# Transformer layer mixing grouped-query attention, a bidirectional linear recurrence and an MLP

A Trainium2 kernel in Tile, and a series of changes to it. Each change is traced through the code, then its result is given.

The kernel keeps activations with features on partitions and splits many fp32 operands into a rounded float32r half and a remainder, so that a few TensorE matmuls per product recover most of the precision. A first phase normalises the input, projects it, and sends q, k, v, gate and recurrence results to DRAM scratch. A second phase loads the sample keys and values into `kv_s`; `guard` finds each query's largest score, and `values` forms scores with two matmuls into a PSUM tile, applies `AF.Exp` and accumulates the value products. Output projection and MLP follow. Python generators interleave the stages in program order, and semaphores generated from the tracked reads and writes of each tile order the engines and DMA queues.

## The inputs

The reference program's inputs, by name, type and shape:

~~~text
x_prompt: float32 [1, 256, 1024]
x_sample: float32 [1, 2048, 1024]
norm_mix_g: float32 [1, 1024]
w_in: float32 [1, 1024, 1792]
q_norm_g: float32 [1, 64]
k_norm_g: float32 [1, 64]
conv_w: float32 [1, 4, 512]
conv_b: float32 [1, 512]
lru_wa: float32 [1, 2, 8, 64, 64]
lru_ba: float32 [1, 2, 512]
lru_wx: float32 [1, 2, 8, 64, 64]
lru_bx: float32 [1, 2, 512]
lru_lambda: float32 [1, 2, 512]
w_out: float32 [1, 1024, 1024]
norm_mlp_g: float32 [1, 1024]
w_up: float32 [1, 1024, 4096]
w_down: float32 [1, 4096, 1024]
norm_final_g: float32 [1024]
~~~

## The kernel

This version passes the check below. Parts that the changes do not touch are left out, as marked.

~~~python
import itertools
import math
from contextlib import ExitStack
import numpy as np
import concourse.bass as bass
import concourse.tile as tile
from concourse import mybir
from concourse._compat import with_exitstack
from concourse.masks import make_identity
F32 = mybir.dt.float32
FR = mybir.dt.float32r
AF = mybir.ActivationFunctionType
ALU = mybir.AluOpType
AX = mybir.AxisListType
PSUM = bass.MemoryType.PSUM
P = 128
D = 1024
KC = D // P
SEQ = 256
DEC = 2048
T = SEQ + DEC
NT = 512
EPS = 1e-6
NFF = 32
G = 4
NG = NFF // G
NORM_AT = 9
EVERY = 5
LRU_EVERY = 1
EVAC = 300
ORDER_S = [6, 0, 2, 7, 13, 12, 8, 4, 1, 3, 11, 5, 9, 10]
ORDER_T = [4, 5, 0, 6, 1, 10, 8, 2, 11, 7, 3, 12, 9, 13]
AHEAD = [4, 3, 3]
WBUFS = [3, 3, 3]
POOL_SUB = 3
PA_AT = [1, 1]
PA_END = 12
SWAP16 = [(i + 16) % 32 for i in range(32)]
V_GMIX, V_GMLP, V_GFIN = 0, 8, 16
V_QG, V_QGS, V_KG, V_KGS = 24, 25, 26, 27
V_CW, V_CB = 28, 44
V_BA, V_BX, V_LAM = 48, 56, 64
NV = 72
def f32(ap):
    return ap.bitcast(F32)
class Ticks:
    def __init__(self):
        self.active = []
    def spawn(self, g):
        self.active.append(g)
        return g
    def tick(self):
        for g in list(self.active):
            if next(g, self) is self:
                self.active.remove(g)
    def drain(self):
        while self.active:
            self.tick()
@with_exitstack
def trunk(ctx, tc, xT, w_in, w_out, w_up, w_down, vecs, wa, wx, cos, sin, outT):
# ... lines 61 to 69 left out
    store = nc.sync.dma_start
    def loadr(out, src):
        load(f32(out), src)
    ticks = Ticks()
    tick, spawn = ticks.tick, ticks.spawn
    const = ctx.enter_context(tc.tile_pool(name="const", bufs=1))
    dram = ctx.enter_context(tc.tile_pool(name="dram", bufs=1, space=bass.MemoryType.DRAM))
    def dtile(shape, name):
        return dram.tile(shape, F32, name=name, tag=name)
    def ctile(shape, name, dt=F32):
        return const.tile(shape, dt, name=name, tag=name)
    vec = ctile([P, NV], "vec")
    load(vec, vecs)
    def vcol(i):
        return vec[:, i:i + 1]
# ... lines 85 to 99 left out
    class WStream:
        def __init__(self, pool, srcs, saved, ahead, bufs, copy, sub):
            self.pool, self.srcs, self.ahead, self.copy, self.sub = pool, srcs, ahead, copy, sub
            self.saved = saved
            self.bufs = dict(zip(("wf", "wh", "wl"), bufs))
            self.at = [0, 0, 0]
            self.f, self.h, self.l = {}, {}, {}
            self.kept = {}
        def _tile(self, tag, dt, i):
            return self.pool.tile([P, 512], dt, tag=tag, name=f"{tag}_{i}", bufs=self.bufs[tag])
        def load(self, end):
            while self.at[0] < end:
                i = self.at[0]
                hi, _, first = self.saved[i]
                if first or hi is None:
                    self.f[i] = self._tile("wf", F32, i)
                    load(self.f[i], self.srcs[i])
                self.at[0] += 1
# ... lines 118 to 144 left out
        def __getitem__(self, ik):
            i, k = ik
            s = slice(P * k, P * k + P)
            return self.h[i][:, s], self.l[i][:, s]
    def faster(g, every):
        for i, _ in enumerate(g):
            if i % (every + 1) != every:
                yield
    def evac(dst, src):
        with tc.high_priority(offset=EVAC):
            act(dst, src, AF.Copy)
    def halves(src):
        return [src[:, 0:512], src[:, 512:1024]]
    def mm3(ps, wh, wl, xh, xl, first, last):
        mm(ps, wh, xh, start=first, stop=False)
        mm(ps, wh, xl, start=False, stop=False)
        mm(ps, wl, xh, start=False, stop=last)
    def rsqrt_newton(ps, r, w, mul):
        act(r, ps, AF.Abs_reciprocal_sqrt, bias=eps)
        mul(w, r, r, op=ALU.mult)
        stt(out=w, in0=ps, scalar=EPS, in1=w, op0=ALU.add, op1=ALU.mult)
        stt(out=r, in0=w, scalar=3.0, in1=r, op0=ALU.subtract, op1=ALU.mult)
# ... lines 167 to 190 left out
    wp = ctx.enter_context(tc.tile_pool(name="w", bufs=1))
    ws = WStream(wp, srcs, saved, AHEAD, WBUFS, lambda i: nc.vector.tensor_copy if i < n1 else nc.scalar.copy,
                 lambda i: gtt if n1 <= i < n1 + nb and i % POOL_SUB else tt)
    ps_m = ctx.enter_context(tc.tile_pool(name="psm", bufs=1, space=PSUM))
    banks = [itertools.cycle(("m0", "m1", "m2"))]
    def mm_tile(name):
        return ps_m.tile([P, NT], F32, tag=next(banks[0]), name=name)
# ... lines 198 to 205 left out
    right = ctx.enter_context(ExitStack())
    def load_keys(r, k1, k2, o, n):
        for k, i in ((k1[0:64], 0), (k1[64:128], 1), (k2[0:64], 0)):
            loadr(k[:, :, o:o + n], k_d[r][i, :, o:o + n].rearrange("(a p) n -> p a n", a=2))
    def load_cat(r, t0, n, up):
        cat = []
        for i in range(4):
            c4 = up.tile([P, G, n], FR, tag=f"u{i % 2}", name=f"cat{i}")
            src = a_d[r][:, i] if i < 2 else r_d["p" if r == "p" else "s"][:, i - 2, :, t0:t0 + n]
            loadr(c4, src.rearrange("c p n -> p c n"))
            cat.append(c4)
        return cat
    with ExitStack() as c1:
        hp = c1.enter_context(tc.tile_pool(name="h1", bufs=2))
        cp = c1.enter_context(tc.tile_pool(name="c1", bufs=1))
        xs_ = right.enter_context(ExitStack())
        xp = xs_.enter_context(tc.tile_pool(name="x1", bufs=KC, side="right"))
        sb = c1.enter_context(tc.tile_pool(name="s1", bufs=1))
        sl = c1.enter_context(tc.tile_pool(name="sl1", bufs=2))
        lr = c1.enter_context(tc.tile_pool(name="lru", bufs=1))
        ps_a = c1.enter_context(tc.tile_pool(name="psa1", bufs=1, space=PSUM))
        ps_g = c1.enter_context(tc.tile_pool(name="psg1", bufs=3, space=PSUM))
        ones_h = cp.tile([P, P], F32, name="ones_h")
# ... lines 229 to 231 left out
        def load_x(t0, n, tag):
            xs = []
            for k in range(KC):
                x = xp.tile([P, NT], F32, tag=tag, name="x")
                load(x[:, :n], xT[k * P:(k + 1) * P, t0:t0 + n])
                xs.append(x)
            return xs
        def norm1(xs, n):
            ps = ps_a.tile([P, 2, NT], F32, tag="st", name="ps_n")
# ... lines 241 to 248 left out
            r = sb.tile([P, NT], F32, tag="acc", name="r1")
            w = sb.tile([P, NT], F32, tag="sq", name="w1")
# ... lines 251 to 259 left out
        def norm1_split(xs, n, out, r=None):
# ... lines 261 to 263 left out
            hh = hp.tile([P, KC, NT], FR, tag="hh", name="hh")
            hl = hp.tile([P, KC, NT], FR, tag="hl", name="hl")
# ... lines 266 to 273 left out
        def norm_acc(xs, n, ps):
            acc = sb.tile([P, NT], F32, tag="acc", name="acc")
            for k in range(KC):
# ... lines 277 to 279 left out
                else:
                    s = sb.tile([P, NT], F32, tag="sq", name="sq")
                    act(s[:, :n], x[:, :n], AF.Square)
                    gtt(acc[:, :n], acc[:, :n], s[:, :n], op=ALU.add)
                if k % 2:
                    yield
            mm(ps[:, 0, :n], ones_d, acc[:, :n], start=True, stop=True)
        sets = [0, 1]
        xs_p = load_x(0, SEQ, "xa")
        ws.load(AHEAD[0])
        h_p = []
        def enter_p():
            r = yield from norm1(xs_p, SEQ)
            yield from norm1_split(xs_p, SEQ, h_p, r)
        for _ in enter_p():
            pass
        CUT = 1022
# ... lines 297 to 301 left out
        ts(lt[0], lam, -1.0, None, op0=ALU.mult)
        tt(lt[1], lt[0], lam, op=ALU.max)
        act(lt[1], lt[1], AF.Exp, scale=-1.0 / 16)
        for _ in range(4):
            tt(lt[1], lt[1], lt[1], op=ALU.mult)
        ts(lt[2], lt[1], 2.0, None, op0=ALU.add)
        nc.vector.reciprocal(lt[2], lt[2])
        tt(lt[1], lt[1], lt[2], op=ALU.mult)
        tt(lt[2], lt[1], lt[1], op=ALU.mult)
# ... lines 311 to 314 left out
        tt(lt[3], lt[3], lt[1], op=ALU.mult)
        ts(lt[4], lt[0], 0.0, None, op0=ALU.max)
        stt(out=lt[4], in0=lt[3], scalar=2.0, in1=lt[4], op0=ALU.mult, op1=ALU.add)
        ts(hrate, lt[4], -4.0, None, op0=ALU.mult)
# ... lines 319 to 325 left out
        def load_gates(c):
            wgf = sl.tile([P, 512], F32, tag="gz", name="wgf", bufs=2).rearrange("p (g d n) -> p g d n", g=2, d=2)
            nc.vector.memset(wgf, 0.0)
            for g, src in enumerate((wa, wx)):
                for b in range(2):
                    store(wgf[64 * b:64 * b + 64, g, :, 64 * b:64 * b + 64],
                          src[:, 2 * c + b].rearrange("d i o -> i d o"))
            wgh = cp.tile([P, 2, 2, P], FR, tag="wgh", name="wgh", bufs=2)
            act(wgh, wgf, AF.Copy)
            wgl = cp.tile([P, 2, 2, P], FR, tag="wgl", name="wgl", bufs=2)
            tt(wgl, wgf, f32(wgh), op=ALU.subtract)
            return wgh, wgl
        def project(i, h, n):
            ps = mm_tile("ps_in")
            for k in range(KC):
                mm3(ps[:, :n], *ws[2 * i + k // 4, k % 4], h[0][:, k, :n], h[1][:, k, :n], k == 0, k == KC - 1)
                if k == 3:
                    tick()
            tick()
            return ps
        def do_gelu(dst, n, ps):
            y = sl.tile([P, NT], F32, tag="gy", name="gy", bufs=2)
            z = sl.tile([P, NT], F32, tag="gz", name="gz", bufs=2)
# ... lines 349 to 353 left out
            yield
            act(z[:, :n], z[:, :n], AF.Tanh, scale=math.sqrt(2.0 / math.pi))
            yield
            stt(out=z[:, :n], in0=z[:, :n], scalar=1.0, in1=y[:, :n], op0=ALU.add, op1=ALU.mult)
            store(dst, z[:, :n])
        def do_qk(q, g, n, m, pos, outs):
            ps = ps_a.tile([P, 2, NT], F32, tag="st", name="ps_q")
            pf = ps.rearrange("p a n -> p (a n)")[:, :n]
            for o in range(0, n, NT):
                w = min(NT, n - o)
                s = sb.tile([P, NT], F32, tag="b", name="qs", bufs=3)
                act(s[:, :w], q[:, o:o + w], AF.Square)
                mm(pf[:, o:o + w], ones_h, s[:, :w], start=True, stop=True)
            yield
            r = sb.tile([P, 1024], F32, tag="r", name="rq")
            act(r[:, :n], pf, AF.Abs_reciprocal_sqrt, bias=eps)
            for o in range(0, n, NT):
                w = min(NT, n - o)
                sw = sb.tile([P, NT], F32, tag="b", name="qsw", bufs=3)
                qq = q[:, o:o + w]
                nc.vector.stream_shuffle(sw[:, :w], qq, SWAP16)
                p0, pw = pos + (o if m > SEQ else 0), min(m, w)
                ct = sb.tile([P, NT], F32, tag="ct", name="ct")
                sn = sb.tile([P, NT], F32, tag="sn", name="sn")
# ... lines 378 to 384 left out
                t = sb.tile([P, NT], F32, tag="b", name="wq", bufs=3)
                rr = r[:, o:o + w]
                gtt(t[:, :w], rr, rr, op=ALU.mult)
                stt(out=t[:, :w], in0=pf[:, o:o + w], scalar=EPS, in1=t[:, :w], op0=ALU.add, op1=ALU.mult)
                stt(out=rr, in0=t[:, :w], scalar=3.0, in1=rr, op0=ALU.subtract, op1=ALU.mult)
                yield
                tt(qq, qq, rr, op=ALU.mult)
                for oo, ww, dh, dl in outs:
                    if oo < o or oo >= o + w:
                        continue
                    qh = sl.tile([P, NT], FR, tag="xh", name="qh", bufs=2)
                    act(qh[:, :ww], q[:, oo:oo + ww], AF.Copy)
                    ql = sl.tile([P, NT], FR, tag="xl", name="ql", bufs=2)
                    tt(ql[:, :ww], q[:, oo:oo + ww], f32(qh[:, :ww]), op=ALU.subtract)
                    store(dh, f32(qh[:, :ww]))
                    store(dl, f32(ql[:, :ww]))
                yield
        def do_v(r, t0, n, ps):
            v = sl.tile([P, NT], F32, tag="gy", name="v", bufs=2)
            evac(v[:, :n], ps[:, :n])
            yield
            pt = ps_g.tile([P, NT], F32, tag="g", name="pt")
# ... lines 407 to 410 left out
            for o in range(0, n // P, 2):
                vt = sl.tile([P, NT], FR, tag="xh", name="vt", bufs=2)
                vv = vt.rearrange("p (i k f) -> p i k f", i=2, k=2)
                for kv in range(2):
                    src = p4[:, o:o + 2, 64 * kv:64 * kv + 64]
                    hi = vv[:, :, kv, 64 - 64 * kv:128 - 64 * kv]
                    act(hi, src, AF.Copy)
                    tt(vv[:, :, kv, 64 * kv:64 * kv + 64], src, f32(hi), op=ALU.subtract)
                store(v_d[r][:, t0 // P + o:t0 // P + o + 2], f32(vv))
                yield
        def lru_gates(gates, xb, xc, gt, o, m, c):
            act(xc[:, o:o + m], xb[:, 0:m], AF.Identity, scale=vcol(V_CW + 4 * c), bias=vcol(V_CB + c))
            for j in range(1, 4):
                stt(out=xc[:, o:o + m], in0=xb[:, j:j + m], scalar=vcol(V_CW + 4 * c + j),
                    in1=xc[:, o:o + m], op0=ALU.mult, op1=ALU.add)
            xh = sl.tile([P, NT], FR, tag="xh", name="xh", bufs=2)
            act(xh[:, :m], xc[:, o:o + m], AF.Copy)
            xl = sl.tile([P, NT], FR, tag="xl", name="xl", bufs=2)
            gtt(xl[:, :m], xc[:, o:o + m], f32(xh[:, :m]), op=ALU.subtract)
            yield
            for d in range(2):
                for g in range(2):
                    ps = ps_g.tile([P, NT], F32, tag="g", name="ps_g")
                    mm3(ps[:, :m], gates[0][:, g, d, :], gates[1][:, g, d, :], xh[:, :m], xl[:, :m], True, True)
                    gi = 8 * g + 4 * d + c
                    act(gt[g][d][:, o:o + m], ps[:, :m], AF.Tanh, scale=0.5, bias=hba[:, gi:gi + 1])
                yield
        gate_w = {}
        LW = 1026
        convs = {}
        def lru(pieces, groups, w, done, gen):
            xc, af, ab, vf, vb = [lr.tile([P, LW], F32, tag=t, name=t) for t in ("xc", "af", "ab", "vf", "vb")]
            s2 = lr.tile([P, 2, LW], F32, tag="s2", name="s2")
# ... lines 444 to 457 left out
            for (a, s, v, d) in ((af, sf, vf, 0), (ab, sb_, vb, 1)):
                for (o, m, c, _) in groups:
                    q = slice(4 * d + c, 4 * d + c + 1)
                    act(s[:, o:o + m], a[:, o:o + m], AF.Tanh, scale=qrate[:, q], bias=qrate[:, q])
                    act(a[:, o:o + m], a[:, o:o + m], AF.Exp, scale=hrate[:, q], bias=hrate[:, q])
                stt(out=v[:, :w], in0=v[:, :w], scalar=1.0, in1=xc[:, :w], op0=ALU.add, op1=ALU.mult)
            yield
            act(s2[:, :, :w], s2[:, :, :w], AF.Sqrt, scale=0.25)
            for (a, s, v) in ((af, sf, vf), (ab, sb_, vb)):
                stt(out=s[:, :w], in0=a[:, :w], scalar=1.0, in1=s[:, :w], op0=ALU.add, op1=ALU.mult)
# ... lines 468 to 473 left out
        def lru_prompt(xb):
            done = []
            yield from lru([(xb[:, c, :], SEQ * c, SEQ, c) for c in range(4)],
                           [(SEQ * c, SEQ, c, None) for c in range(4)], 4 * SEQ, done, 0)
            while len(gelus["p"]) < 4 or any(g in ticks.active for g in gelus["p"]):
                yield
            for c in range(4):
                ge = sb.tile([P, NT], F32, tag="b", name="ge", bufs=3)
                load(ge[:, :SEQ], gel_d["p"][c])
                lru_out(sl, r_d["p"][c], ge[:, :SEQ], *[t[:, SEQ * c:SEQ * c + SEQ] for t in done], 0.0)
                yield
        def lru_sample(c, xb, hf, gen):
            gate_w.pop(c, None)
            mine = cuts[2:] if hf else cuts[:2]
            t0 = mine[0][0]
            n = sum(m for _, m in mine)
            done = []
            yield from lru([(xb[:, o - t0:], o - t0, m, c) for o, m in mine],
                           [(0, n, c, cfw[:, c:c + 1] if hf else None)], n, done, gen)
            if hf == 0:
                nc.vector.tensor_copy(cfw[:, c:c + 1], done[2][:, n - 1:n])
            for d, t in zip(sp_d[c], done):
                store(d[:, t0:t0 + n], t[:, :n])
        def lru_out(pool, dst, ge, ab, ub, hf, init):
            w = ge.shape[1]
            scan(ub[:, ::-1], ab[:, ::-1], ub[:, ::-1], init, op0=ALU.mult, op1=ALU.add)
            gtt(hf, hf, ub, op=ALU.add)
            stt(out=hf, in0=hf, scalar=0.5, in1=ge, op0=ALU.mult, op1=ALU.mult)
            rh = pool.tile([P, NT], FR, tag="xh", name="rh", bufs=2)
            act(rh[:, :w], hf, AF.Copy)
            rl = pool.tile([P, NT], FR, tag="xl", name="rl", bufs=2)
            tt(rl[:, :w], hf, f32(rh[:, :w]), op=ALU.subtract)
            store(dst[0], f32(rh[:, :w]))
            store(dst[1], f32(rl[:, :w]))
        def attention_p(heads):
            def xa(name, dt=FR):
                return xp.tile([P, NT], dt, tag="xa", name=name)
            k1, k2, vv = [xp.tile([P, NT], FR, tag="xb", name=t) for t in ("k1p", "k2p", "vvp")]
            vv = vv.rearrange("p (c a n) -> p c a n", a=2, n=P)
            k1, k2 = [t.rearrange("p (a n) -> p a n", a=2) for t in (k1, k2)]
            load_keys("p", k1, k2, 0, SEQ)
            nc.gpsimd.memset(f32(k2[64:65]), 1.0)
            loadr(vv, v_d["p"])
            yield
            for j in heads:
                o_sb = xp.tile([P, NT], F32, tag="xb", name="osbp")
                accs = []
                for kv in range(2):
                    rows = slice(64 * kv, 64 * kv + 64)
                    other = slice(64 - 64 * kv, 128 - 64 * kv)
                    qd, ql = xa("qdp"), xa("qlp")[0:65]
                    for t, i in ((qd[0:64], 0), (qd[64:128], 0), (ql[0:64], 1)):
                        loadr(t.rearrange("p (j n) -> p j n", j=2), q_d["p"][j:j + 2, i, rows, :].rearrange("j p n -> p j n"))
                    yield
                    mx = sb.tile([P, 4], F32, tag="mxp", name="mxp", bufs=2)
                    for i in range(0, 4, 2):
                        s = ps_m.tile([P, NT], F32, tag="m2", name="s_mxp")
                        for e in range(2):
                            mm(s[:, e * SEQ:(e + 1) * SEQ], qd[:, (i + e) * P:(i + e + 1) * P], k1[:, kv, :],
                               start=True, stop=True)
                        nc.vector.tensor_reduce(mx[:, i:i + 2], s.rearrange("p (e n) -> p e n", e=2), axis=AX.X, op=ALU.max)
                    yield
                    pm = ps_m.tile([P, NT], F32, tag="m2", name="pmp")
                    for i in range(4):
                        nc.tensor.transpose(pm[0:1, i * P:(i + 1) * P], mx[:, i:i + 1], ident)
                    act(ql[64:65, :], pm[0:1, :], AF.Copy, scale=-1.0)
                    yield
                    pfs, parts = [], []
                    for c in range(2):
                        ks = slice(c * P, (c + 1) * P)
                        s = ps_m.tile([P, NT], F32, tag="m2", name="s_tp")
                        mm(s, k1[:, kv, ks], qd, start=True, stop=False)
                        mm(s, k2[0:65, kv, ks], ql, start=False, stop=True)
                        pf = xa("pfp", F32)
                        act(pf, s, AF.Exp)
# ... lines 549 to 556 left out
                    po = ps_m.tile([P, NT], F32, tag="m2", name="pop")
# ... lines 558 to 562 left out
                    ah, al = [xp.tile([P, NT], FR, tag="xb", name=t) for t in ("ahp", "alp")]
# ... lines 564 to 567 left out
                pden = ps_m.tile([P, NT], F32, tag="m2", name="pdenp")
# ... lines 569 to 574 left out
                oh, ol = xa("ohp"), xa("olp")
                act(oh, o_sb, AF.Copy)
                tt(ol, o_sb, f32(oh), op=ALU.subtract)
                for i, t in enumerate((oh, ol)):
                    store(a_d["p"][j:j + 2, i].rearrange("j p n -> p j n"), f32(t).rearrange("p (j n) -> p j n", j=2))
        XW = 4 * (SEQ + 3)
# ... lines 581 to 585 left out
        def lru_worker():
            while queue or not closed:
                if queue:
                    yield from queue.pop(0)
                yield
# ... lines 591 to 594 left out
        def norms(items):
            for xs in items:
                yield from norm1(xs, NT)
            for xs in items:
                yield from norm1_split(xs, NT, h_s)
        spawn(norms([xs0, xs1]))
        xb = lr.tile([P, XW], F32, tag="xb", name="xb_p", bufs=2)
        xb4 = xb.rearrange("p (c n) -> p c n", c=4)
        nc.vector.memset(xb4[:, :, 0:2], 0.0)
        nc.vector.memset(xb4[:, :, SEQ + 2:SEQ + 3], 0.0)
        qs = sb.tile([P, 1024], F32, tag="a", name="q_p", bufs=2)
        for i, m in enumerate(order_p):
# ... lines 607 to 620 left out
            elif m == 4:
                ks = sb.tile([P, 1024], F32, tag="a", name="k_p", bufs=2)
                evac(ks[:, :SEQ], ps[:, :SEQ])
                spawn(do_qk(ks, qkg[:, 2:4], SEQ, SEQ, 0, [(0, SEQ, k_d["p"][0], k_d["p"][1])]))
            else:
                spawn(do_v("p", 0, SEQ, ps))
        sets.append(0)
        for hf in range(2):
            for ii, m in enumerate((order_s, order_t)[hf]):
# ... lines 630 to 640 left out
                if hf and ii == PA_END:
# ... lines 642 to 645 left out
                    u_p2 = right.enter_context(tc.tile_pool(name="up2", bufs=2, side="right"))
                    h_p2 = right.enter_context(tc.tile_pool(name="hp2", bufs=1, side="right"))
                    cat = load_cat("p", 0, SEQ, u_p2)
                if 6 <= m < 10:
# ... lines 650 to 653 left out
                    xb = lr.tile([P, XW], F32, tag="xb", name="xb", bufs=2)
                    if hf == 0:
                        nc.vector.memset(xb[:, 0:2], 0.0)
                        off = 2
                    else:
                        nc.vector.tensor_copy(xb[:, 0:4], tail[:, c, :])
                        nc.vector.memset(xb[:, 1028:1029], 0.0)
                        off = 4
                if m <= 4:
                    qs = sb.tile([P, 1024], F32, tag="a", name="qk", bufs=2)
# ... lines 664 to 678 left out
                if 6 <= m < 10:
                    if hf == 0:
                        nc.vector.tensor_copy(tail[:, c, :], xb[:, 2 + 1020:2 + 1024])
                    convs[gen] = 3 if hf else 2
                    queue.append(lru_sample(c, xb, hf, gen))
                elif m <= 4:
                    outs = []
                    for t in range(2):
                        if m == 4:
                            t0 = 1024 * hf + NT * t
                            outs.append((NT * t, NT, k_d["s"][0, :, t0:t0 + NT], k_d["s"][1, :, t0:t0 + NT]))
                        else:
                            outs.append((NT * t, NT, q_d[f"s{2 * hf + t}"][m, 0], q_d[f"s{2 * hf + t}"][m, 1]))
                    g = qkg[:, 2:4] if m == 4 else qkg[:, 0:2]
                    spawn(do_qk(qs, g, 1024, 1024, 1024 * hf, outs))
        closed.append(True)
        ticks.drain()
    with ExitStack() as c2:
        banks[0] = itertools.cycle(("m0", "m1"))
        sm = c2.enter_context(tc.tile_pool(name="m2", bufs=1))
        kvp = c2.enter_context(tc.tile_pool(name="kv", bufs=1))
        qp = c2.enter_context(tc.tile_pool(name="q2", bufs=2))
        pp = c2.enter_context(tc.tile_pool(name="p2", bufs=3))
        sb = c2.enter_context(tc.tile_pool(name="s2", bufs=2))
        ps_s = c2.enter_context(tc.tile_pool(name="pss", bufs=2, space=PSUM))
        ps_x = c2.enter_context(tc.tile_pool(name="psx", bufs=1, space=PSUM))
        kv_s = [kvp.tile([P, 2, DEC], FR, tag="k1", name="k1"), kvp.tile([65, 2, DEC], FR, tag="k2", name="k2"),
                kvp.tile([P, DEC // P, 320], FR, tag="vv", name="vv2")]
        nc.gpsimd.memset(f32(kv_s[1][64:65]), 1.0)
        nc.gpsimd.memset(f32(kv_s[2][:, :, 128:192]), 1.0)
        def load_kv():
            for o in range(0, DEC, NT):
                load_keys("s", *kv_s[:2], o, NT)
                yield
            for o in range(0, DEC // P, 4):
                for kv in range(2):
                    loadr(kv_s[2][:, o:o + 4, 192 * kv:192 * kv + P], v_d["s"][:, o:o + 4, kv])
                yield
        units = []
        for r, _, _ in segs[1:]:
            for j in range(4):
                for kv in range(2):
                    rows = slice(64 * kv, 64 * kv + 64)
                    units.append((kv_s, DEC, kv, [q_d[r][j, i, rows, :] for i in range(2)],
                                  [a_d[r][j, i] for i in range(2)], 1))
        def qview(ap, nj):
            return ap.rearrange("p (j n) -> p j n", j=nj) if nj > 1 else ap
        def load_q(u):
            _, _, _, q, _, nj = units[u]
            qd = qp.tile([P, NT], FR, tag="qd", name="qd", bufs=3)
            loadr(qview(qd[0:64], nj), q[0])
            loadr(qview(qd[64:128], nj), q[0])
            return qd
        def load_ql(u):
            _, _, _, q, _, nj = units[u]
            ql = qp.tile([65, NT], FR, tag="ql", name="ql2")
            loadr(qview(ql[0:64], nj), q[1])
            return ql
        qt = {}
        def guard(u):
            (k1, _, _), nk, kv, _, _, _ = units[u]
            if u + 1 < len(units):
                qt[u + 1] = load_q(u + 1)
            qd = qt[u]
            ql = load_ql(u)
            qt[u] = (qd, ql)
            w = min(nk, NT)
            nb = nk // w
            mx = sb.tile([P, 4, 4], F32, tag="mx", name="mx", bufs=2)
            for b in range(nb):
                for i in range(4):
                    s = ps_x.tile([P, NT], F32, tag="aux", name="s_mx", bufs=2)
                    mm(s[:, :w], qd[:, i * P:(i + 1) * P], k1[:, kv, b * w:(b + 1) * w], start=True, stop=True)
                    nc.vector.tensor_reduce(mx[:, i, b:b + 1], s[:, :w], axis=AX.X, op=ALU.max)
                    yield
            m4 = mx[:, :, 0]
            if nb > 1:
                m4 = sb.tile([P, 4], F32, tag="m4", name="m4", bufs=2)
                nc.vector.tensor_reduce(m4, mx[:, :, :nb], axis=AX.X, op=ALU.max)
            yield
            pm = ps_x.tile([P, NT], F32, tag="aux", name="pm", bufs=2)
            for i in range(4):
                nc.tensor.transpose(pm[0:1, i * P:(i + 1) * P], m4[:, i:i + 1], ident)
            act(ql[64:65, :], pm[0:1, :], AF.Copy, scale=-1.0)
        def finish(u, accs, o_sb, sd):
            _, _, _, _, out, nj = units[u]
            pden = ps_x.tile([P, NT], F32, tag="aux", name="pden", bufs=2)
            for i, (hv, a) in enumerate(accs):
                mm(pden, hv, a, start=i == 0, stop=i == 3)
            rc = sb.tile([P, NT], F32, tag="sh", name="rc", bufs=1)
            tt(rc, pden, sd, op=ALU.add)
            yield
            for i in range(4):
                nc.vector.reciprocal(rc[:, i * P:(i + 1) * P], rc[:, i * P:(i + 1) * P])
                yield
            gtt(o_sb, o_sb, rc, op=ALU.mult)
            yield
            oh = sb.tile([P, NT], FR, tag="dh", name="oh", bufs=2)
            act(oh, o_sb, AF.Copy)
            ol = sb.tile([P, NT], FR, tag="dl", name="ol", bufs=2)
            tt(ol, o_sb, f32(oh), op=ALU.subtract)
            store(out[0], qview(f32(oh), nj))
            store(out[1], qview(f32(ol), nj))
            finished.append(u)
        finished = []
        finals = []
        pair = []
        def combine(u, po, pq, acc):
            kv = units[u][2]
            rows = slice(64 * kv, 64 * kv + 64)
            other = slice(64 - 64 * kv, 128 - 64 * kv)
            if kv == 0:
                pair[:] = [sb.tile([P, NT], F32, tag="osb", name="osb", bufs=1),
                           sb.tile([P, NT], F32, tag="sd", name="sd", bufs=1), []]
            o_sb, sd, accs = pair
            sh = sb.tile([P, NT], F32, tag="sh", name="sh", bufs=1)
            act(sh[rows, :], po[other, :], AF.Copy)
            act(sd[rows, :], pq[other, :], AF.Copy)
            tt(o_sb[rows, :], po[rows, :], sh[rows, :], op=ALU.add)
            tt(o_sb[rows, :], pq[rows, :], o_sb[rows, :], op=ALU.add)
            yield
            ah = sb.tile([P, NT], FR, tag="dh", name="dh", bufs=2)
            act(ah, acc, AF.Copy)
            al = sb.tile([P, NT], FR, tag="dl", name="dl", bufs=2)
            tt(al, acc, f32(ah), op=ALU.subtract)
            accs += [(half[kv], ah), (half[kv], al)]
            yield
            if kv == 1:
                yield from finish(u, accs, o_sb, sd)
        LAG = 3
        def attention():
# ... lines 810 to 813 left out
            for u, (kvt, nk, kv, _, _, _) in enumerate(units):
                nkc = nk // P
                k1, k2, vv = kvt
                qd, ql = qt.pop(u)
                g = guard(u + 1) if u + 1 < len(units) else iter(())
                acc = sb.tile([P, NT], F32, tag="acc2", name="acc2", bufs=2)
                po = ps_x.tile([P, NT], F32, tag="o", name="po")
                pq = ps_m.tile([P, NT], F32, tag="m2", name="pq")
                tail.append(values(u, po, pq, acc, vv, kv, nkc, qd, ql, k1, k2))
                i = 0
                while i < nkc or g is not None:
# ... lines 825 to 836 left out
        def values(u, po, pq, acc, vv, kv, nkc, qd, ql, k1, k2):
            p = {}
            whole, part = 192 * kv, 64 + 64 * kv
            for c in range(nkc + LAG):
                if c < nkc:
                    ks = slice(c * P, (c + 1) * P)
                    s = ps_s.tile([P, NT], F32, tag="s", name="s_t")
                    mm(s, k1[:, kv, ks], qd, start=True, stop=False)
                    mm(s, k2[:, kv, ks], ql, start=False, stop=True)
                if c >= LAG:
                    i = c - LAG
                    ph, pl = p.pop(i)
                    mm(po, vv[:, i, whole:whole + P], ph, start=i == 0, stop=i == nkc - 1)
                    mm(pq, vv[:, i, part:part + P], pl, start=i == 0, stop=i == nkc - 1)
                if c < nkc:
                    act(s, s, AF.Exp)
                    ph = pp.tile([P, NT], FR, tag="ph", name="ph", bufs=LAG + 1)
                    act(ph, s, AF.Copy)
                    pl = pp.tile([P, NT], FR, tag="pl", name="pl", bufs=LAG)
                    tt(pl, s, f32(ph), op=ALU.subtract)
                    if c == 1:
                        gtt(acc, f32(p[0][0]), f32(ph), op=ALU.add)
# ... lines 859 to 863 left out
        def mean_sq(acc, n):
            ps = ps_x.tile([P, NT], F32, tag="aux", name="ps_st", bufs=2)
            mm(ps[:, :n], ones_d, acc[:, :n], start=True, stop=True)
            return ps
        def sum_sq(acc, m, src, n):
            if m == 0:
                act(acc[:, :n], src, AF.Square)
            else:
                s = sm.tile([P, NT], F32, tag="ev", name="sq", bufs=2)
                act(s[:, :n], src, AF.Square)
                gtt(acc[:, :n], acc[:, :n], s[:, :n], op=ALU.add)
        at = itertools.count(n1)
        def out_evac(r, m, t0, n, ps, hh, hl, acc):
            x = sm.tile([P, NT], F32, tag="xr", name="xr", bufs=2)
            load(x[:, :n], xT[m * P:(m + 1) * P, t0:t0 + n])
            tt(x[:, :n], x[:, :n], ps[:, :n], op=ALU.add)
            act(hh[:, m, :n], x[:, :n], AF.Identity, scale=vcol(V_GMLP + m))
            stt(out=hl[:, m, :n], in0=x[:, :n], scalar=vcol(V_GMLP + m), in1=f32(hh[:, m, :n]),
                op0=ALU.mult, op1=ALU.subtract)
            store(x2_d[r][m], x[:, :n])
            sum_sq(acc, m, x[:, :n], n)
# ... lines 885 to 893 left out
        def up_evac(ps, n, uh, ul, f):
            e = sm.tile([P, NT], F32, tag="ev", name="rl2", bufs=2)
            act(e[:, :n], ps[:, :n], AF.Relu)
            act(uh[:, f, :n], e[:, :n], AF.Square)
            gtt(e[:, :n], e[:, :n], e[:, :n], op=ALU.mult)
            yield
            tt(ul[:, f, :n], e[:, :n], f32(uh[:, f, :n]), op=ALU.subtract)
        def final(r, t0, n, ys, r2):
            acc = sm.tile([P, NT], F32, tag="accf", name="accf", bufs=1)
            for m in range(KC):
                y = ys[m]
                x = sm.tile([P, NT], F32, tag="xr", name="x2r", bufs=2)
# ... lines 906 to 913 left out
            rr = sm.tile([P, NT], F32, tag="accf", name="r3", bufs=1)
            w = sm.tile([P, NT], F32, tag="ev", name="w3", bufs=2)
# ... lines 916 to 923 left out
        def last_prepare(r, n, y, m, r2):
            x = sm.tile([P, NT], F32, tag="xr", name="x2r", bufs=2)
            load(x[:, :n], x2_d[r][m])
            gtt(y[:, :n], y[:, :n], r2[:, :n], op=ALU.mult)
            yield
            gtt(y[:, :n], y[:, :n], x[:, :n], op=ALU.add)
        def last_add(y, s, m, ps, r2, sq):
            z = sm.tile([P, NT], F32, tag="ev", name="zl", bufs=2)[:, s]
# ... lines 932 to 943 left out
        def last_end(t0, s, ys, sums):
            yield
            ps = ps_x.tile([P, NT], F32, tag="aux", name="ps_f", bufs=2)[:, s]
# ... lines 947 to 949 left out
            rr = sm.tile([P, NT], F32, tag="xr", name="rl", bufs=2)[:, s]
            w = sm.tile([P, NT], F32, tag="xr", name="wl", bufs=2)[:, s]
# ... lines 952 to 958 left out
        def mlp(r, t0, n, hp, up, yp, cat, last=False):
            hh = hp.tile([P, KC, n], FR, tag="hh", name="h2h")
            hl = hp.tile([P, KC, n], FR, tag="hl", name="h2l")
            acc = sm.tile([P, NT], F32, tag="r2", name="accm", bufs=1)
# ... lines 963 to 974 left out
            ys = [yp.tile([P, n], F32, tag="y", name=f"y{m}") for m in range(KC)]
            us = {}
            for kind, g, f in up_down():
                if kind == "u":
                    if f == 0:
                        us[g] = (up.tile([P, G, n], FR, tag="u0", name="uh"), up.tile([P, G, n], FR, tag="u1", name="ul"))
# ... lines 981 to 1005 left out
            if last:
                uh, ul = us[NG - 1]
                for o in range(0, n, n // 2):
                    s = slice(o, o + n // 2)
                    sq = sm.tile([P, NT], F32, tag="accf", name="sql", bufs=1)
# ... lines 1011 to 1022 left out
        def lru_back(ob):
            for c in range(4):
                init = 0.0
                for t0, m in reversed(cuts):
                    s = slice(t0, t0 + m)
                    ts_ = [ob.tile([P, NT], F32, tag=t, name=t, bufs=2)[:, :m] for t in ("ab", "ub", "hf", "ge")]
# ... lines 1029 to 1039 left out
        with ExitStack() as c3:
            back = spawn(lru_back(c3.enter_context(tc.tile_pool(name="back", bufs=2))))
            mlp(*segs[0], h_p2, u_p2, c3.enter_context(tc.tile_pool(name="yp2", bufs=8)), cat)
# ... lines 1043 to 1045 left out
        hp = c2.enter_context(tc.tile_pool(name="h2", bufs=1))
        yp = c2.enter_context(tc.tile_pool(name="y2", bufs=8))
        up = c2.enter_context(tc.tile_pool(name="u2", bufs=2))
# ... lines 1049 to 1079 left out
def _layout(i):
# ... lines 1081 to 1092 left out
    qg = np.tile(a["q_norm_g"][0], 2)
    kg = np.tile(a["k_norm_g"][0], 2)
# ... lines 1095 to 1105 left out
_INS = ["xT", "w_in", "w_out", "w_up", "w_down", "vecs", "wa", "wx", "cos", "sin"]
def kernel(**inputs):
# ... lines 1108 to 1112 left out
    for name in _INS:
        arrays[f"in_{name}_dram"] = lay[name]
        args.append(nc.dram_tensor(f"in_{name}_dram", lay[name].shape, mybir.dt.from_np(lay[name].dtype),
                                   kind="ExternalInput").ap())
    args.append(nc.dram_tensor("out_0_dram", (D, T), F32, kind="ExternalOutput").ap())
# ... lines 1118 to 1123 left out
~~~

## The check

Each version is built for the chip and then run in the instruction-level simulator with its race detector on. The run must end, and the outputs must be finite and agree with the reference within bounds. A version can fail by a data race (a PSUM bank conflict among them), a semaphore race, a deadlock, NaN or inf, wrong values, a read of memory that it has not written, or a refusal by the build. The simulator fills memory that was never written with NaN and refuses most reads of bytes that still belong to an earlier tile. Tile gives a tile its slot at its first write; tiles of one tag take their slots in the order in which the code first writes them, while other ready work may be reordered; a deadlock over slots is found when the kernel is built.

## Change 1, to the kernel above

~~~diff
--- before.py
+++ after.py
@@ -702,14 +702,20 @@
         sb = c2.enter_context(tc.tile_pool(name="s2", bufs=2))
         ps_s = c2.enter_context(tc.tile_pool(name="pss", bufs=2, space=PSUM))
         ps_x = c2.enter_context(tc.tile_pool(name="psx", bufs=1, space=PSUM))
-        kv_s = [kvp.tile([P, 2, DEC], FR, tag="k1", name="k1"), kvp.tile([65, 2, DEC], FR, tag="k2", name="k2"),
+        kv_s = [kvp.tile([P, 2, DEC], FR, tag="k1", name="k1"), kvp.tile([P, 2, DEC], FR, tag="k2", name="k2"),
                 kvp.tile([P, DEC // P, 320], FR, tag="vv", name="vv2")]
-        nc.gpsimd.memset(f32(kv_s[1][64:65]), 1.0)
+        nc.gpsimd.memset(f32(kv_s[1][0:64]), 0.0)
+        nc.gpsimd.memset(f32(kv_s[1][0:1]), 1.0)
+        q2s = [qp.tile([P, NT], FR, tag=f"q2{i}", name="q2", bufs=1) for i in range(2)]
+        for t in q2s:
+            nc.gpsimd.memset(f32(t[0:64]), 0.0)
         nc.gpsimd.memset(f32(kv_s[2][:, :, 128:192]), 1.0)
         def load_kv():
             for o in range(0, DEC, NT):
-                load_keys("s", *kv_s[:2], o, NT)
-                yield
+                for t, i in ((kv_s[0][0:64], 0), (kv_s[0][64:128], 0), (kv_s[1][64:128], 1)):
+                    loadr(t[:, :, o:o + NT], k_d["s"][i, :, o:o + NT].rearrange("(a p) n -> p a n", a=2))
+                if o % (2 * NT):
+                    yield
             for o in range(0, DEC // P, 4):
                 for kv in range(2):
                     loadr(kv_s[2][:, o:o + 4, 192 * kv:192 * kv + P], v_d["s"][:, o:o + 4, kv])
@@ -727,12 +733,12 @@
             _, _, _, q, _, nj = units[u]
             qd = qp.tile([P, NT], FR, tag="qd", name="qd", bufs=3)
             loadr(qview(qd[0:64], nj), q[0])
-            loadr(qview(qd[64:128], nj), q[0])
+            loadr(qview(qd[64:128], nj), q[1])
             return qd
         def load_ql(u):
             _, _, _, q, _, nj = units[u]
-            ql = qp.tile([65, NT], FR, tag="ql", name="ql2")
-            loadr(qview(ql[0:64], nj), q[1])
+            ql = q2s[u % 2]
+            loadr(qview(ql[64:128], nj), q[0])
             return ql
         qt = {}
         def guard(u):
@@ -745,11 +751,16 @@
             w = min(nk, NT)
             nb = nk // w
             mx = sb.tile([P, 4, 4], F32, tag="mx", name="mx", bufs=2)
-            for b in range(nb):
+            for b in range(0, nb, 2):
                 for i in range(4):
-                    s = ps_x.tile([P, NT], F32, tag="aux", name="s_mx", bufs=2)
-                    mm(s[:, :w], qd[:, i * P:(i + 1) * P], k1[:, kv, b * w:(b + 1) * w], start=True, stop=True)
-                    nc.vector.tensor_reduce(mx[:, i, b:b + 1], s[:, :w], axis=AX.X, op=ALU.max)
+                    ss = [ps_x.tile([P, NT], F32, tag="aux", name="s_mx", bufs=2) for _ in range(2)]
+                    for e, t in enumerate((qd, ql)):
+                        rows = slice(64 * e, 64 * e + 64)
+                        mm(ss[e], t[rows, i * P:(i + 1) * P], k1[rows, kv, (b + e) * w:(b + e + 1) * w],
+                           start=True, stop=True)
+                    for e in range(2):
+                        nc.vector.tensor_reduce(mx[:, i, b + e:b + e + 1], ss[e], axis=AX.X, op=ALU.max)
+                    yield
                     yield
             m4 = mx[:, :, 0]
             if nb > 1:
@@ -759,7 +770,7 @@
             pm = ps_x.tile([P, NT], F32, tag="aux", name="pm", bufs=2)
             for i in range(4):
                 nc.tensor.transpose(pm[0:1, i * P:(i + 1) * P], m4[:, i:i + 1], ident)
-            act(ql[64:65, :], pm[0:1, :], AF.Copy, scale=-1.0)
+            act(ql[0:1, :], pm[0:1, :], AF.Copy, scale=-1.0)
         def finish(u, accs, o_sb, sd):
             _, _, _, _, out, nj = units[u]
             pden = ps_x.tile([P, NT], F32, tag="aux", name="pden", bufs=2)
~~~

The sample attention's key and query rows are rearranged with persistent `q2s` tiles, `guard` handles key blocks in pairs, and `load_kv` yields after every second key block. Two things are to be checked: whether both blocks of `k1` that a `guard` step reads are loaded by an earlier instruction, and whether the rows of `k1`, `k2`, `qd` and `ql` pair into each needed product once.

`o % (2 * NT)` is 0 at `o` = 0 and 1024 and 512 at the other two, so the first step of `load_kv` issues blocks 0 and 1 and the second issues blocks 2 and 3. With two yields per `i`, `guard` still yields 16 times in the loop; it first reads blocks 0 and 1 at resumption 1, blocks 2 and 3 at resumption 9. The printed kernel reads block 0 and block 2 at those resumptions, which takes at least one and three load steps. The caller is untouched, so both pairs are issued ahead, and each matmul waits for its load.

Both halves of `k1` hold k-high, and `qd` holds q-high above q-low: two products. `k2` is 1.0 in row 0, 0 in rows 1 to 63 and k-low below; `ql` is the negated maximum, zeros and q-high. That adds k-low times q-high and subtracts the maximum once.

`guard` multiplies q-high by k-high in either row half, each into its own `ss` bank; both reductions follow before the next yield, so the two `aux` slots can be freed. The two `q2s` tiles take the 2 KiB each that two `ql` slots took, and a refill of one waits for the tracked reads of it that come before in program order.

Verdict: it passes the check.

Result: the version passed the check.

## Change 2, on top of change 1

~~~diff
--- before.py
+++ after.py
@@ -733,7 +733,7 @@
             _, _, _, q, _, nj = units[u]
             qd = qp.tile([P, NT], FR, tag="qd", name="qd", bufs=3)
             loadr(qview(qd[0:64], nj), q[0])
-            loadr(qview(qd[64:128], nj), q[1])
+            loadr(qview(qd[64:128], nj), q[0])
             return qd
         def load_ql(u):
             _, _, _, q, _, nj = units[u]
~~~

`load_q` now fills rows 64 to 127 of `qd` from `q[0]` instead of `q[1]`. Two things are to be checked: whether the two matmuls into `s` in `values` still sum each hi/lo product of q and k exactly once, and whether the maximum that `guard` writes into `ql` still keeps the scores passed to `AF.Exp` in range.

Both halves of `k1` are loaded from index 0 of `k_d["s"]`, so rows 0 to 63 and 64 to 127 both hold k-high. With `qd` holding q-high in both halves, `mm(s, k1[:, kv, ks], qd, start=True, stop=False)` contracts 128 rows into twice k-high times q-high. The second matmul adds k-low times q-high and the negated maximum. The main product is counted twice, and k-high times q-low is not formed.

`guard` contracts only 64 rows at a time: `qd[0:64]` for one block and `ql[64:128]` for the next. Its maximum M is therefore taken over single products. At the key that attains M, `s` becomes about 2M - M = M where it should be near zero.

fp32 cannot hold exp of more than about 88.7, so `act(s, s, AF.Exp)` writes inf into `s` wherever the doubled score less M passes that; queries that stay in range get the softmax of doubled scores. The lost q-low product is a second fault, but it is a small finite term, and the overflow in `s` comes first.

Verdict: it produces NaN or inf.

Result: the version produced NaN or inf.

~~~text
NonfiniteError: dt.float32@s_t_5840_set:[[512, 128], [1, 512]]_acted has 643 nonfinite elements, 0.98114013671875%
~~~

## Change 3, on top of change 1

~~~diff
--- before.py
+++ after.py
@@ -751,16 +751,11 @@
             w = min(nk, NT)
             nb = nk // w
             mx = sb.tile([P, 4, 4], F32, tag="mx", name="mx", bufs=2)
-            for b in range(0, nb, 2):
+            for b in range(nb):
                 for i in range(4):
-                    ss = [ps_x.tile([P, NT], F32, tag="aux", name="s_mx", bufs=2) for _ in range(2)]
-                    for e, t in enumerate((qd, ql)):
-                        rows = slice(64 * e, 64 * e + 64)
-                        mm(ss[e], t[rows, i * P:(i + 1) * P], k1[rows, kv, (b + e) * w:(b + e + 1) * w],
-                           start=True, stop=True)
-                    for e in range(2):
-                        nc.vector.tensor_reduce(mx[:, i, b + e:b + e + 1], ss[e], axis=AX.X, op=ALU.max)
-                    yield
+                    s = ps_x.tile([P, NT], F32, tag="aux", name="s_mx", bufs=2)
+                    mm(s[:, :w], qd[:, i * P:(i + 1) * P], k1[:, kv, b * w:(b + 1) * w], start=True, stop=True)
+                    nc.vector.tensor_reduce(mx[:, i, b:b + 1], s[:, :w], axis=AX.X, op=ALU.max)
                     yield
             m4 = mx[:, :, 0]
             if nb > 1:
~~~

`guard` returns to one full-height matmul of `qd` and `k1` per key block, with one reduction and one yield each. Two things are to be checked: whether contracting all 128 rows of `qd` and `k1` in their present layout gives a maximum that fits the scores in `values`, and whether `load_kv` has issued each block of `k1` before the first `guard` reads it.

`qd` holds q-high in rows 0 to 63 and q-low in rows 64 to 127, and both halves of `k1` hold k-high. One 128-row contraction gives k-high times the whole of q. The scores in `values` begin with the same product of `k1` and `qd`, and besides the negated maximum `k2` and `ql` add only k-low times q-high, where k-low is what rounding to float32r left of k. The maximum misses only that small term, so the argument of `AF.Exp` stays near zero or below. With `w` = 512 and `nb` = 4, all 16 entries of `mx` are written before `m4` is reduced.

`guard` reads block b first at resumption 4b + 1, that is 1, 5, 9 and 13. The printed kernel reads the same block at the same resumption, with `load_kv` yielding after every block, so its caller must have given at least b + 1 load steps by then. Here one step issues blocks 0 and 1 and two steps issue all four. After b + 1 steps block b is therefore issued, and the tracked dependency makes the matmul wait for its load.

Verdict: it passes the check.

Result: the version passed the check.

## Change 4, on top of change 1

~~~diff
--- before.py
+++ after.py
@@ -770,7 +770,7 @@
             pm = ps_x.tile([P, NT], F32, tag="aux", name="pm", bufs=2)
             for i in range(4):
                 nc.tensor.transpose(pm[0:1, i * P:(i + 1) * P], m4[:, i:i + 1], ident)
-            act(ql[0:1, :], pm[0:1, :], AF.Copy, scale=-1.0)
+            act(ql[64:65, :], pm[0:1, :], AF.Copy, scale=-1.0)
         def finish(u, accs, o_sb, sd):
             _, _, _, _, out, nj = units[u]
             pden = ps_x.tile([P, NT], F32, tag="aux", name="pden", bufs=2)
~~~

`guard` now writes the negated maximum to row 64 of `ql` instead of row 0. Two things are to be checked: whether the row of `ql` that receives the maximum meets the row of ones in `kv_s[1]` when `values` multiplies `k2` by `ql`, and whether rows 64 to 127 of `ql` still hold `q[0]` at that matmul.

In `kv_s[1]` the ones stand in row 0, written by `nc.gpsimd.memset(f32(kv_s[1][0:1]), 1.0)`; rows 64 to 127 are loaded with k-low. Row 0 of `ql` keeps the zero of the `q2s` memset, so the row of ones contributes 1.0 times 0. The negated maximum in row 64 meets element 0 of k-low, the small remainder of a float32r rounding.

`load_ql` fills rows 64 to 127 of `ql` from `q[0]` at the start of `guard`, and the `act` at its end overwrites row 64. When `mm(s, k2[:, kv, ks], ql, start=False, stop=True)` reads the tile, element 0 of q-high is gone, and minus the maximum times a key's remainder stands in its place.

The scores thus reach `act(s, s, AF.Exp)` with their maximum not subtracted. fp32 cannot hold exp of more than about 88.7, so every raw score past that becomes inf in `s`. The overwritten query element is a second fault; it shifts scores by a finite amount, while the overflow appears directly in the exponential's output.

Verdict: it produces NaN or inf.

Result: the version produced NaN or inf.

~~~text
NonfiniteError: dt.float32@s_t_5840_set:[[512, 128], [1, 512]]_acted has 5514 nonfinite elements, 8.4136962890625%
~~~
